# Start step of the differential-attention pipeline within the first block's slab schedule

A Trainium2 kernel in raw Bass, reviewed for correctness before it was run.

## The reference

~~~python
import math
import jax, jax.numpy as jnp
from jax import lax
import numpy as np
D_MODEL = 1024
BATCH = 1
SEQ = 256
DEPTH = 1
RET_HEADS = 8
RET_DK = 64
RET_DV = 128
RET_CHUNK = 128
DIFF_HEADS = 8
DIFF_DK = 64
DIFF_DV = 2 * DIFF_DK
Q_BLOCK = 128
EPS = 1e-6
RET_QK = RET_HEADS * RET_DK
RET_V = RET_HEADS * RET_DV
DIFF_QK = DIFF_HEADS * 2 * DIFF_DK
DIFF_V = DIFF_HEADS * DIFF_DV
IN_SPLITS = (RET_QK, RET_QK, RET_V, RET_V, DIFF_QK, DIFF_QK, DIFF_V, DIFF_V, D_MODEL, D_MODEL)
N_IN = 2 * RET_QK + 2 * RET_V + 2 * DIFF_QK + 2 * DIFF_V + 2 * D_MODEL
def rms_norm(x, g):
    xf = x.astype(jnp.float32)
    xf = xf * lax.rsqrt(jnp.mean(xf * xf, axis=-1, keepdims=True) + EPS)
    return xf * g.astype(jnp.float32)
def retention(q, k, v):
    B, S, H, dk = q.shape
    dv = v.shape[-1]
    C = RET_CHUNK
    n = S // C
    log_gamma = jnp.log1p(-jnp.exp2(-5.0 - jnp.arange(H, dtype=jnp.float32)))
    pos = jnp.arange(C, dtype=jnp.float32)
    rel = pos[:, None] - pos[None, :]
    inner_decay = jnp.where(rel >= 0, jnp.exp(jnp.maximum(rel, 0.0)[None] * log_gamma[:, None, None]), 0.0)
    q_decay = jnp.exp((pos + 1.0)[None] * log_gamma[:, None])
    k_decay = jnp.exp((C - 1.0 - pos)[None] * log_gamma[:, None])
    chunk_decay = jnp.exp(C * log_gamma)
    def to_chunks(t):
        return t.astype(jnp.float32).reshape(B, n, C, H, t.shape[-1]).transpose(1, 0, 3, 2, 4)
    qc = to_chunks(q)
    kc = to_chunks(k) * (dk ** -0.5)
    vc = to_chunks(v)
    def step(state, inp):
        qi, ki, vi = inp
        scores = jnp.einsum('bhnd,bhmd->bhnm', qi, ki) * inner_decay
        out = (jnp.einsum('bhnm,bhme->bhne', scores, vi)
               + jnp.einsum('bhnd,bhde->bhne', qi, state) * q_decay[..., None])
        state = (state * chunk_decay[:, None, None]
                 + jnp.einsum('bhmd,bhme->bhde', ki * k_decay[..., None], vi))
        return state, out
    state0 = jnp.zeros((B, H, dk, dv), jnp.float32)
    _, out = lax.scan(step, state0, (qc, kc, vc))
    return out.transpose(1, 0, 3, 2, 4).reshape(B, S, H, dv)
def diff_attention(q, k, v, lam):
    B, S, H, _, dk = q.shape
    slopes = jnp.exp2(-8.0 * jnp.arange(1, H + 1, dtype=jnp.float32) / H)
    q = q.astype(jnp.float32) * (dk ** -0.5)
    k = k.astype(jnp.float32)
    v = v.astype(jnp.float32)
    outs = []
    for i in range(S // Q_BLOCK):
        start, end = i * Q_BLOCK, (i + 1) * Q_BLOCK
        qb = q[:, start:end]
        kb = k[:, :end]
        vb = v[:, :end]
        dist = (jnp.arange(start, end)[:, None] - jnp.arange(end)[None, :]).astype(jnp.float32)
        s = jnp.einsum('bqhjd,bkhjd->bhjqk', qb, kb) - slopes[None, :, None, None, None] * dist
        s = jnp.where(dist >= 0, s, -jnp.inf)
        p = jax.nn.softmax(s, axis=-1)
        a = p[:, :, 0] - lam * p[:, :, 1]
        outs.append(jnp.einsum('bhqk,bkhe->bqhe', a, vb))
    return jnp.concatenate(outs, axis=1)
def first_inputs(seed: int = 0) -> dict:
    key = jax.random.key(seed)
    ks = jax.random.split(key, 15)
    f32 = jnp.float32
    n = lambda k, s: jax.random.normal(k, s, f32)
    return {
        "x": n(ks[0], (BATCH, SEQ, D_MODEL)),
        "norm_g": 1.0 + 0.02 * n(ks[1], (DEPTH, D_MODEL)),
        "w_in": n(ks[2], (DEPTH, D_MODEL, N_IN)) * D_MODEL ** -0.5,
        "ret_norm_g": 1.0 + 0.02 * n(ks[3], (DEPTH, RET_V)),
        "ret_w_o": n(ks[4], (DEPTH, RET_V, D_MODEL)) * RET_V ** -0.5,
        "diff_q_norm_g": 1.0 + 0.02 * n(ks[5], (DEPTH, DIFF_DK)),
        "diff_k_norm_g": 1.0 + 0.02 * n(ks[6], (DEPTH, DIFF_DK)),
        "diff_lq1": 0.1 * n(ks[7], (DEPTH, DIFF_DK)),
        "diff_lk1": 0.1 * n(ks[8], (DEPTH, DIFF_DK)),
        "diff_lq2": 0.1 * n(ks[9], (DEPTH, DIFF_DK)),
        "diff_lk2": 0.1 * n(ks[10], (DEPTH, DIFF_DK)),
        "diff_sub_norm_g": 1.0 + 0.02 * n(ks[11], (DEPTH, DIFF_V)),
        "diff_w_o": n(ks[12], (DEPTH, DIFF_V, D_MODEL)) * DIFF_V ** -0.5,
        "w_out": n(ks[13], (DEPTH, D_MODEL, D_MODEL)) * D_MODEL ** -0.5,
    }
def first_block(x, norm_g, w_in, ret_norm_g, ret_w_o, diff_q_norm_g, diff_k_norm_g,
              diff_lq1, diff_lk1, diff_lq2, diff_lk2, diff_sub_norm_g, diff_w_o, w_out):
    B, S, _ = x.shape
    split_idx = [int(v) for v in np.cumsum(IN_SPLITS)[:-1]]
    for l in range(DEPTH):
        h = rms_norm(x, norm_g[l]).astype(x.dtype)
        z = jnp.einsum('bsd,dn->bsn', h, w_in[l])
        (q_r, k_r, v_r, gate_r, q_d, k_d, v_d, gate_d,
         mg_r, mg_d) = jnp.split(z, split_idx, axis=-1)
        o_r = retention(q_r.reshape(B, S, RET_HEADS, RET_DK),
                        k_r.reshape(B, S, RET_HEADS, RET_DK),
                        v_r.reshape(B, S, RET_HEADS, RET_DV))
        o_r = rms_norm(o_r, ret_norm_g[l].reshape(RET_HEADS, RET_DV)).reshape(B, S, RET_V)
        o_r = (o_r * jax.nn.silu(gate_r.astype(jnp.float32))).astype(x.dtype)
        y_r = jnp.einsum('bse,ed->bsd', o_r, ret_w_o[l])
        lam_init = 0.8 - 0.6 * math.exp(-0.3 * l)
        lam = (jnp.exp(jnp.sum(diff_lq1[l].astype(jnp.float32) * diff_lk1[l].astype(jnp.float32)))
               - jnp.exp(jnp.sum(diff_lq2[l].astype(jnp.float32) * diff_lk2[l].astype(jnp.float32)))
               + lam_init)
        qd = rms_norm(q_d.reshape(B, S, DIFF_HEADS, 2, DIFF_DK), diff_q_norm_g[l])
        kd = rms_norm(k_d.reshape(B, S, DIFF_HEADS, 2, DIFF_DK), diff_k_norm_g[l])
        o_d = diff_attention(qd, kd, v_d.reshape(B, S, DIFF_HEADS, DIFF_DV), lam)
        o_d = rms_norm(o_d, diff_sub_norm_g[l].reshape(DIFF_HEADS, DIFF_DV)) * (1.0 - lam_init)
        o_d = (o_d.reshape(B, S, DIFF_V) * jax.nn.silu(gate_d.astype(jnp.float32))).astype(x.dtype)
        y_d = jnp.einsum('bse,ed->bsd', o_d, diff_w_o[l])
        m = jax.nn.sigmoid(mg_r) * y_r + jax.nn.sigmoid(mg_d) * y_d
        x = (x + jnp.einsum('bsd,de->bse', m, w_out[l])).astype(x.dtype)
    return x
DEPTH_2 = 2
N_A = DEPTH_2 // 2
N_B = DEPTH_2 - N_A
N_HEADS = 16
HEAD_DIM = D_MODEL // N_HEADS
D_FF = 2816
CONV_WIDTH = 31
RMS_EPS = 1e-6
LN_EPS = 1e-5
HALF_STEP = 0.5
def rms_norm_2(x, g):
    xf = x.astype(jnp.float32)
    y = xf * lax.rsqrt(jnp.mean(xf * xf, axis=-1, keepdims=True) + RMS_EPS)
    return (y * g.astype(jnp.float32)).astype(x.dtype)
def layer_norm(x, g, b):
    xf = x.astype(jnp.float32)
    mu = jnp.mean(xf, axis=-1, keepdims=True)
    xc = xf - mu
    var = jnp.mean(xc * xc, axis=-1, keepdims=True)
    y = xc * lax.rsqrt(var + LN_EPS) * g.astype(jnp.float32) + b.astype(jnp.float32)
    return y.astype(x.dtype)
def swiglu_ffn(x, w_gate, w_up, w_down):
    return (jax.nn.silu(x @ w_gate) * (x @ w_up)) @ w_down
def conformer_conv(x, w_pw1, b_pw1, w_dw, b_dw, ln_g, ln_b, w_pw2, b_pw2):
    h = x @ w_pw1 + b_pw1
    a, gate = jnp.split(h, 2, axis=-1)
    h = a * jax.nn.sigmoid(gate)
    h = lax.conv_general_dilated(
        h, w_dw[:, None, :].astype(h.dtype),
        window_strides=(1,), padding=[(CONV_WIDTH - 1, 0)],
        dimension_numbers=('NWC', 'WIO', 'NWC'),
        feature_group_count=D_MODEL) + b_dw
    h = jax.nn.silu(layer_norm(h, ln_g, ln_b))
    return h @ w_pw2 + b_pw2
def split_heads(t):
    b, s, _ = t.shape
    return t.reshape(b, s, N_HEADS, HEAD_DIM).transpose(0, 2, 1, 3)
def stick_breaking_attention(q, k, v):
    s_len = q.shape[2]
    scale = HEAD_DIM ** -0.5
    outs = []
    for blk in range(s_len // Q_BLOCK):
        start = blk * Q_BLOCK
        end = start + Q_BLOCK
        qb = q[:, :, start:end]
        kb = k[:, :, :end]
        vb = v[:, :, :end]
        z = jnp.einsum('bhqd,bhkd->bhqk', qb, kb, preferred_element_type=jnp.float32) * scale
        t_pos = jnp.arange(start, end)[:, None]
        s_pos = jnp.arange(end)[None, :]
        causal = s_pos < t_pos
        log_beta = jax.nn.log_sigmoid(z)
        log_one_minus = jnp.where(causal, jax.nn.log_sigmoid(-z), 0.0)
        log_remain = lax.cumsum(log_one_minus, axis=3, reverse=True) - log_one_minus
        weights = jnp.where(causal, jnp.exp(log_beta + log_remain), 0.0)
        outs.append(jnp.einsum('bhqk,bhkd->bhqd', weights.astype(vb.dtype), vb))
    return jnp.concatenate(outs, axis=2)
def second_inputs(seed: int = 0) -> dict:
    key = jax.random.key(seed)
    ks = jax.random.split(key, 32)
    f32 = jnp.float32
    def w(k, shape, fan_in):
        return jax.random.normal(k, shape, f32) * (fan_in ** -0.5)
    def gain(k, shape):
        return 1.0 + 0.02 * jax.random.normal(k, shape, f32)
    def bias(k, shape):
        return 0.01 * jax.random.normal(k, shape, f32)
    D, F = D_MODEL, D_FF
    return {
        "x": jax.random.normal(ks[0], (BATCH, SEQ, D), f32),
        "ffn1_norm": gain(ks[1], (DEPTH_2, D)),
        "ffn1_w_gate": w(ks[2], (DEPTH_2, D, F), D),
        "ffn1_w_up": w(ks[3], (DEPTH_2, D, F), D),
        "ffn1_w_down": w(ks[4], (DEPTH_2, F, D), F),
        "mix_norm": gain(ks[5], (DEPTH_2, D)),
        "ffn2_norm": gain(ks[6], (DEPTH_2, D)),
        "ffn2_w_gate": w(ks[7], (DEPTH_2, D, F), D),
        "ffn2_w_up": w(ks[8], (DEPTH_2, D, F), D),
        "ffn2_w_down": w(ks[9], (DEPTH_2, F, D), F),
        "conv_w_pw1": w(ks[10], (N_A, D, 2 * D), D),
        "conv_b_pw1": bias(ks[11], (N_A, 2 * D)),
        "conv_w_dw": w(ks[12], (N_A, CONV_WIDTH, D), CONV_WIDTH),
        "conv_b_dw": bias(ks[13], (N_A, D)),
        "conv_ln_g": gain(ks[14], (N_A, D)),
        "conv_ln_b": bias(ks[15], (N_A, D)),
        "conv_w_pw2": w(ks[16], (N_A, D, D), D),
        "conv_b_pw2": bias(ks[17], (N_A, D)),
        "kv_norm": gain(ks[18], (D,)),
        "w_kv": w(ks[19], (D, 2 * D), D),
        "attn_w_q": w(ks[20], (N_B, D, D), D),
        "attn_w_o": w(ks[21], (N_B, D, D), D),
        "final_norm": gain(ks[22], (D,)),
    }
def second_block(x, ffn1_norm, ffn1_w_gate, ffn1_w_up, ffn1_w_down, mix_norm,
              ffn2_norm, ffn2_w_gate, ffn2_w_up, ffn2_w_down,
              conv_w_pw1, conv_b_pw1, conv_w_dw, conv_b_dw, conv_ln_g, conv_ln_b,
              conv_w_pw2, conv_b_pw2, kv_norm, w_kv, attn_w_q, attn_w_o, final_norm):
    b, s, d = x.shape
    h = x
    k_shared = None
    v_shared = None
    for layer in range(DEPTH_2):
        h = h + HALF_STEP * swiglu_ffn(rms_norm_2(h, ffn1_norm[layer]),
                                       ffn1_w_gate[layer], ffn1_w_up[layer], ffn1_w_down[layer])
        u = rms_norm_2(h, mix_norm[layer])
        if layer < N_A:
            i = layer
            h = h + conformer_conv(u, conv_w_pw1[i], conv_b_pw1[i], conv_w_dw[i], conv_b_dw[i],
                                   conv_ln_g[i], conv_ln_b[i], conv_w_pw2[i], conv_b_pw2[i])
        else:
            i = layer - N_A
            q = split_heads(u @ attn_w_q[i])
            o = stick_breaking_attention(q, k_shared, v_shared)
            o = o.transpose(0, 2, 1, 3).reshape(b, s, d)
            h = h + o @ attn_w_o[i]
        h = h + HALF_STEP * swiglu_ffn(rms_norm_2(h, ffn2_norm[layer]),
                                       ffn2_w_gate[layer], ffn2_w_up[layer], ffn2_w_down[layer])
        if layer == N_A - 1:
            kv = rms_norm_2(h, kv_norm) @ w_kv
            k_flat, v_flat = jnp.split(kv, 2, axis=-1)
            k_shared = split_heads(k_flat)
            v_shared = split_heads(v_flat)
    return rms_norm_2(h, final_norm)
def setup_inputs(seed=0):
    out = dict(first_inputs(seed))
    for name, value in second_inputs(seed + 1).items():
        if name != "x":
            out[name + "_2"] = value
    return out
def reference(
    x, norm_g, w_in, ret_norm_g, ret_w_o, diff_q_norm_g, diff_k_norm_g, diff_lq1, diff_lk1,
    diff_lq2, diff_lk2, diff_sub_norm_g, diff_w_o, w_out, ffn1_norm_2, ffn1_w_gate_2,
    ffn1_w_up_2, ffn1_w_down_2, mix_norm_2, ffn2_norm_2, ffn2_w_gate_2, ffn2_w_up_2,
    ffn2_w_down_2, conv_w_pw1_2, conv_b_pw1_2, conv_w_dw_2, conv_b_dw_2, conv_ln_g_2,
    conv_ln_b_2, conv_w_pw2_2, conv_b_pw2_2, kv_norm_2, w_kv_2, attn_w_q_2, attn_w_o_2,
    final_norm_2,
):
    x = first_block(
        x, norm_g, w_in, ret_norm_g, ret_w_o, diff_q_norm_g, diff_k_norm_g, diff_lq1, diff_lk1,
        diff_lq2, diff_lk2, diff_sub_norm_g, diff_w_o, w_out,
    )
    return second_block(
        x, ffn1_norm_2, ffn1_w_gate_2, ffn1_w_up_2, ffn1_w_down_2, mix_norm_2, ffn2_norm_2,
        ffn2_w_gate_2, ffn2_w_up_2, ffn2_w_down_2, conv_w_pw1_2, conv_b_pw1_2, conv_w_dw_2,
        conv_b_dw_2, conv_ln_g_2, conv_ln_b_2, conv_w_pw2_2, conv_b_pw2_2, kv_norm_2, w_kv_2,
        attn_w_q_2, attn_w_o_2, final_norm_2,
    )
_drawn_inputs = setup_inputs
def setup_inputs(seed=0):
    import zlib
    import numpy as np
    out = dict(_drawn_inputs(seed))
    spreads = {}
    factors = {'ret_norm_g': 8.0,
     'diff_q_norm_g': 8.0,
     'diff_k_norm_g': 8.0,
     'diff_lq1': 200.0,
     'diff_lk1': 46.352,
     'diff_lq2': 8.0,
     'diff_lk2': 8.0,
     'diff_sub_norm_g': 8.0,
     'ffn1_norm_2': 5.305,
     'mix_norm_2': 4.666,
     'ffn2_norm_2': 6.256,
     'conv_b_pw1_2': 32.222,
     'conv_b_dw_2': 22.959,
     'conv_ln_g_2': 19.764,
     'conv_ln_b_2': 39.9,
     'conv_b_pw2_2': 28.198,
     'kv_norm_2': 18.5,
     'final_norm_2': 25.778}
    for name, (base, spread) in spreads.items():
        noise = np.random.default_rng([zlib.crc32(name.encode()), seed]).standard_normal(out[name].shape)
        drawn = base * np.exp(spread * noise) if base else spread * noise
        out[name] = __import__('jax').numpy.asarray(drawn.astype(out[name].dtype))
    for name, factor in factors.items():
        out[name] = (out[name] * factor).astype(out[name].dtype)
    return out
~~~

## The kernel before

This version passed the check below.

Parts that the change does not touch are left out, as marked.

~~~python
import math
from contextlib import ExitStack
import numpy as np
import concourse.bass as bass
from concourse import mybir
F32 = mybir.dt.float32
F32R = mybir.dt.float32r
ACT = mybir.ActivationFunctionType
ALU = mybir.AluOpType
AX = mybir.AxisListType
P = 128
T = 256
TT = T // P
D = 1024
KT = D // P
CW = 512
SLOTS = 4
AHEAD = 2
SLAB_K = 4
F = 2816
FW = CW // 2
FC = F // FW
FT = F // P
DOWN_SLABS = 2 * FT // SLAB_K
FFN_SLABS = 2 * FC + DOWN_SLABS
EPS, LN_EPS = 1e-6, 1e-5
TAPS = 31
RH, RDK, RDV = 8, 64, 128
DH, DDK = 8, 64
SH, SDK = 16, 64
SP = 3
CLAMP = 40.0
LOG_GAMMA = [math.log1p(-2.0 ** (-5 - i)) for i in range(RH)]
KV_ORDER = [(c + 2 * i, half) for i in range(2) for half in range(2) for c in range(2)]
LAM_INIT = 0.8 - 0.6
FIRST_CHUNKS = 24
QR, KR, VR, QD, KD, VD, GR, MR, GD, MD, WR, WD, WO = 0, 1, 2, 4, 6, 8, 10, 12, 14, 16, 18, 20, 22
W_IN_COLS = ([0, 512, 1024, 1536] + [3072, 3584, 4096, 4608, 5120, 5632] + [2048, 2560]
# ... lines 39 to 53 left out
PLACE, SLABS = places()
HIST = TAPS - 1
WINDOW = P + HIST
SPEC_A = P
SPEC_B = 3 * (WINDOW // 2 - 1) + 2 - SPEC_A
SPEC_COLS = 2 * P
# ... lines 60 to 69 left out
        table[:, r] = analyse(k, part, own)
        table[P - HIST:, SPEC_COLS + r] = analyse(k, part, np.arange(HIST))
        for q in range(4):
            table[32 * q:32 * q + TAPS, 2 * SPEC_COLS + r] = analyse(k, part, HIST - np.arange(TAPS))
        angle = 2 * np.pi * ((k * own) % WINDOW) / WINDOW
        co, si = np.cos(angle) / WINDOW, np.sin(angle) / WINDOW
        back = co if k in (0, WINDOW // 2) else 2 * {"re": co + si, "im": si - co, "sum": -si}[part]
        half, row = divmod(r, P)
        table[row, 3 * SPEC_COLS + half * P:3 * SPEC_COLS + (half + 1) * P] = back
    table[SPEC_B, 3 * SPEC_COLS + P:] = 1.0
    return table.astype(np.float32)
GAINS = ["norm_g", "ret_norm_g", "diff_sub_norm_g", "ffn1a", "ffn1b", "mixa", "mixb", "ffn2a", "ffn2b", "kv",
         "ln_g", "ln_b"]
GROW = {n: i * KT for i, n in enumerate(GAINS)}
NG = len(GAINS) * KT
RS_X, RS_F1A, RS_MIXA, RS_F2A, RS_KV, RS_MIXB, RS_F2B, RS_OUT = range(8)
def pair_order(n):
    order = [(0, 0), (1, 0), (0, 1), (1, 1)]
    for c in range(2, n):
        order += [(c, 0), (c, 1)]
    return order
def plain_order(n):
    return [(c, h) for c in range(n) for h in range(2)]
def build(nc, A, out):
    with ExitStack() as ctx:
        def sb(name, shape, dt=F32, to=ctx):
            return to.enter_context(nc.sbuf_tensor(name, shape, dt))
        def sem(name):
            return ctx.enter_context(nc.semaphore(name))
        raw = sb("raw", [P, SLOTS, SLAB_K * CW])
        whi = sb("whi", [P, SLOTS, SLAB_K * CW], F32R)
        wlo = sb("wlo", [P, SLOTS, SLAB_K * CW], F32R)
        h = sb("h", [P, TT, D])
        aT = sb("aT", [P, KT, 2, T], F32R)
        aT_hi, aT_lo = aT[:, :, 0, :], aT[:, :, 1, :]
        ident = sb("ident", [P, P])
        gain = sb("gain", [P, NG])
        mhalf = sb("mhalf", [P, 32])
        stats = sb("stats", [P, TT, 2, 6])
        rs = sb("rs", [P, 8, TT])
        rs_tmp = sb("rs_tmp", [P, 8, TT])
        rs_down = sb("rs_down", [P, 8, TT])
        rs_half = sb("rs_half", [P, TT])
        mv = sb("mv", [P, TT, 2])
        msq = sb("msq", [P, TT])
        dqk_g = sb("dqk_g", [P, 2])
        dqk_s = sb("dqk_s", [P, 2])
        sb("align", [P, 112])
        first = ExitStack()
        rowbuf = sb("rowbuf", [P, TT, D], to=first)
        rowbuf2 = sb("rowbuf2", [P, TT, D], to=first)
        qkT_d = sb("qkT_d", [P, 2 * DH, T], to=first)
        qk_r = sb("qk_r", [P, TT, D], to=first)
        v_r = sb("v_r", [P, TT, D], to=first)
        qkT_r = sb("qkT_r", [P, KT, T], to=first)
        bT_hi = sb("bT_hi", [P, KT, T], F32R, to=first)
        bT_lo = sb("bT_lo", [P, KT, T], F32R, to=first)
        prob = sb("prob", [P, 2, 3 * P], to=first)
        attw = sb("attw", [P, 3 * P], to=first)
        gain_rows = attw[:, 0:P]
        attT = sb("attT", [P, 2, 3 * P], to=first)
        rel = sb("rel", [P, T], to=first)
        headbias = sb("headbias", [P, 2, T], to=first)
        ss_r = sb("ss_r", [P, TT, RH], to=first)
        c_r = sb("c_r", [P, TT, RH], to=first)
        ss_d = sb("ss_d", [P, TT, DH], to=first)
        c_d = sb("c_d", [P, TT, DH], to=first)
        ss_qk = sb("ss_qk", [P, TT, 4, 8], to=first)
        r_qk = sb("r_qk", [P, TT, 4, 8], to=first)
        lvec = v_r[:, 0, 0:4 * DDK].rearrange("p (a d) -> p a d", d=DDK)
        lprod = sb("lprod", [P, DDK], to=first)
        lsum = sb("lsum", [P, 2], to=first)
        lpair = sb("lpair", [P, 2], to=first)
        lexp = sb("lexp", [P, 2], to=first)
        neglam = sb("neglam", [P, 1], to=first)
        mx = sb("mx", [P, 2, 4], to=first)
        nmx = sb("nmx", [P, 2, 4], to=first)
        psums = sb("psums", [P, 2, 4], to=first)
        rsums = sb("rsums", [P, 2, 4], to=first)
        squares = sb("squares", [P, CW], to=first)
        tanhs = squares
        gated = prob[:, :, :].rearrange("p a n -> p (a n)")[:, 0:CW]
        first.close()
        second = ExitStack()
        act_out = sb("act_out", [P, 2, FW // P, T], to=second)
        hid = sb("hid", [P, 2, FW // P, T], to=second)
        ones = sb("ones", [P, P], to=second)
        rdiag = sb("rdiag", [P, TT, P], to=second)
        rsb = sb("rsb", [P, T], to=second)
        hT_hi = sb("hT_hi", [P, FT, T], F32R, to=second)
        hT_lo = sb("hT_lo", [P, FT, T], F32R, to=second)
        kT = sb("kT", [P, KT, T], to=second)
        vS = sb("vS", [P, TT, D], to=second)
        g_out = sb("g_out", [P, D], to=second)
        low_part = sb("low_part", [P, 2, FW // P, T], to=second)
        second.close()
        conv = ExitStack()
        sb("conv_from", [P, 2 * 2 * TT * FW + P + TT * P + T], to=conv)
        u = sb("u", [P, TT, D], to=conv)
        spec = sb("spec", [P, 2, TT, D], to=conv)
        tap_spec = sb("tap_spec", [P, 2, D], to=conv)
        yn = sb("yn", [P, TT, D], to=conv)
        pre = sb("pre", [P, 2, TT, CW], to=conv)
        yT = pre[:, :, :, :].rearrange("p a b n -> p (a b n)").rearrange("p (k n) -> p k n", n=T)
        pbias = sb("pbias", [P, 4, CW], to=conv)
        b2 = sb("b2", [P, D], to=conv)
        table = sb("table", [P, 4 * SPEC_COLS], to=conv)
        taps = sb("taps", [P, D // 4], to=conv)
        ystat = sb("ystat", [P, TT, 2, 6], to=conv)
        ymv = sb("ymv", [P, TT, 2], to=conv)
        ydev = sb("ydev", [P, TT], to=conv)
        yrs = sb("yrs", [P, TT], to=conv)
        ln_eps = sb("ln_eps", [P, 1], to=conv)
        own_tokens = table[:, 0:SPEC_COLS]
        last_tokens = table[:, SPEC_COLS:2 * SPEC_COLS]
        of_taps = table[:, 2 * SPEC_COLS:3 * SPEC_COLS]
        back = table[:, 3 * SPEC_COLS:4 * SPEC_COLS]
        spectrum = nc.inline_tensor(spectrum_table(), name="spectrum").ap()
        conv.close()
        stick = ExitStack()
        sb("stick_from", [P, 2 * 2 * TT * FW + P + TT * P + T], to=stick)
        qT = sb("qT", [P, KT, T], to=stick)
        sp_raw = sb("sp_raw", [P, SP, 2, 3 * P], to=stick)
        sp = sb("sp", [P, SP, 2, 3 * P], to=stick)
        wexp = sb("wexp", [P, SP, 2, 3 * P], to=stick)
        cmask = sb("cmask", [P, 3 * P], to=stick)
        ntri = sb("ntri", [P, P], to=stick)
        nones = sb("nones", [P, P], to=stick)
        stick.close()
        acc_pair = [ctx.enter_context(nc.psum_tensor(f"acc{p}", [P, TT, CW], F32)) for p in range(2)]
        acc = [[pair[:, t, :] for t in range(TT)] for pair in acc_pair]
        tp_pair = ctx.enter_context(nc.psum_tensor("tp", [P, 2, CW], F32))
        tp = [tp_pair[:, i, :] for i in range(2)]
        att_pair = ctx.enter_context(nc.psum_tensor("att", [P, 2, CW], F32))
        att = [att_pair[:, i, :] for i in range(2)]
        spair = [att_pair, acc_pair[1], tp_pair]
        landed = [sem(f"slab_landed{i}") for i in range(SLOTS)]
        hi_ready = sem("hi_ready")
        lo_ready = sem("lo_ready")
        half_done = sem("half_done")
        acc_free = sem("acc_free")
        act_read = sem("act_read")
        rdiag_ready = sem("rms_diagonal_ready"); rsb_mm = sem("rms_spread"); rsb_ready = sem("rms_rows_ready")
        gate_ready = sem("gate_scaled"); low_copied = sem("low_products_copied"); rs_down_ready = sem("rs_halved")
        silu_made = sem("silu_made"); hid_ready = sem("hidden_ready")
        hid_hi = sem("hidden_high"); hid_lo = sem("hidden_low")
        tp_ready = sem("tp_ready")
        tp_hi = sem("tp_hi")
        tp_lo = sem("tp_lo")
        norm_g_landed = sem("norm_g_landed")
        gains_landed = sem("other_gains_landed")
        small_landed = sem("small_vectors_landed")
        x_landed = sem("x_landed")
        x_again = sem("x_again")
        conv_dma = sem("conv_dma")
        taps_landed = sem("taps_landed")
        gout_landed = sem("gout_landed")
        pool_ready = sem("pool_ready")
        gain_t = sem("gain_transposed")
        gain_ready = sem("gain_ready")
        stat_ready = sem("stat_ready")
        pool_step = sem("pool_step")
        dve_step = sem("dve_step")
        act_step = sem("act_step")
        rs_ready = sem("rs_ready")
        lexp_ready = sem("lexp_ready")
        lsum_ready = sem("lsum_ready")
        rt_fill = sem("ret_transposed"); rt_done = sem("ret_qk_copied")
        rb_ready = sem("decay_ready"); r_score = sem("ret_scored"); r_prob = sem("ret_decayed")
        r_out = sem("ret_multiplied"); r_done = sem("ret_read")
        cr_ready = sem("ret_scales_ready")
        qk_ss = sem("qk_summed"); qk_rs = sem("qk_scales_ready")
        dt_fill = sem("diff_transposed"); dt_done = sem("diff_qk_copied")
        db_ready = sem("alibi_ready"); d_score = sem("diff_scored"); d_max = sem("diff_maxed")
        d_exp = sem("diff_exped"); d_comb = sem("diff_combined"); d_tr = sem("diff_weights_transposed")
        d_trc = sem("diff_weights_copied"); d_out = sem("diff_multiplied"); d_done = sem("diff_read")
        cd_ready = sem("diff_scales_ready")
        od_ready = sem("diff_gated")
        glu_sig = sem("glu_sigmoided"); glu_done = sem("glu_multiplied")
        pad_ready = sem("constants_set")
        tap_mm = sem("taps_analysed"); tap_done = sem("tap_spectrum_copied")
        fwd_mm = sem("tokens_analysed"); prod_done = sem("spectra_multiplied"); inv_mm = sem("tokens_made_again")
        dev_ready = sem("deviation_ready"); yrs_ready = sem("inverse_deviation_ready"); ystat_ready = sem("conv_variance_ready")
        normed = sem("normed"); yn_tr = sem("normed_transposed"); siluc = sem("conv_silu")
        silh = sem("conv_high"); silo = sem("conv_split")
        pw2_early = sem("pw2_first_tokens"); pw2_left = sem("pw2_left_columns")
        s_score = sem("stick_scored"); s_min = sem("stick_clamped"); s_ln = sem("stick_ln")
        s_sp = sem("stick_softplus"); s_spm = sem("stick_masked"); s_cum = sem("stick_cumulated")
        s_exp = sem("stick_exped"); s_arg = sem("stick_log_weights"); s_pv = sem("stick_multiplied")
        s_hi = sem("stick_out_high"); s_lo = sem("stick_out_low")
        out_ready = sem("out_ready")
        out_landed = sem("out_landed")
        def ffn_pair(name, c, up):
            g = PLACE[name].g
            ring = [acc_pair[(g + 1) % 2], att_pair, acc_pair[g % 2]]
            return ring[(2 * (c - 1) + up) % 3]
        GAIN_STEP = 8
        LAM_STEP = 4
        RET0 = 9
        DTR0 = 18
        DIF0 = 22
        ORT = 34
        ODT = 36
        p1, p2a, pkv, pq, po = PLACE["pw1"], PLACE["pw2"], PLACE["kv"], PLACE["q"], PLACE["o"]
        FFNS = [("ffn1a", RS_F1A), ("ffn2a", RS_F2A), ("ffn1b", RS_KV), ("ffn2b", RS_F2B)]
        act_base, n = {}, 0
        for c in list(range(QD, QD + 4)) + list(range(GR, GR + 8)):
            act_base[c] = n
            n += 2
        SPREADS = ["ffn1a", "ffn2a", "kv", "q", "ffn2b"]
        def y_banks(t):
            return acc[(PLACE["pw1"].g + 1 + t) % 2]
        pw2_banks = [att, acc[(PLACE["pw1"].g + 1) % 2]]
        FFN_AT = {name: i for i, (name, _) in enumerate(FFNS)}
        block = ctx.enter_context(nc.Block())
        @block.sync
        def _(sp_):
            for t in range(TT):
                sp_.dma_start(h[:, t, :], A["x"][0, t * P:(t + 1) * P, :]).then_inc(x_landed, 16)
            def load(k, top, bottom, halves=2):
                if k >= SLOTS:
                    sp_.wait_ge(lo_ready, k - SLOTS + 1)
                for q, src in enumerate((top, bottom)):
                    dst = raw[:, k % SLOTS, :].rearrange("p (k n) -> p k n", n=CW)
                    dst = dst[:, 2 * q:2 * q + 2, :] if halves == 2 else dst[:, :, q * FW:(q + 1) * FW]
                    sp_.dma_start(dst, src).then_inc(landed[k % SLOTS], 16)
            def rows(w, kt, nkt, col, width=CW):
                return w[kt * P:(kt + nkt) * P, col].rearrange("(k p) n -> p k n", p=P)
            def square(k0, w, order):
                for s, (col, half) in enumerate(order):
                    cols = slice(col, col + CW)
                    load(k0 + s, rows(w, 4 * half, 2, cols), rows(w, 4 * half + 2, 2, cols))
            def gated_pair(k, wg, wu, col, half):
                load(k, rows(wg, 4 * half, 4, col), rows(wu, 4 * half, 4, col), halves=1)
            def ffn(name, wg, wu, wd):
                k0 = PLACE[name].k
                for s, (c, half) in enumerate(pair_order(FC)):
                    gated_pair(k0 + s, wg, wu, slice(c * FW, (c + 1) * FW), half)
                for s in range(DOWN_SLABS):
                    parts = []
                    for q in (2 * s, 2 * s + 1):
                        n, pair = divmod(q, FT // 2)
                        parts.append(rows(wd, 2 * pair, 2, slice(n * CW, (n + 1) * CW)))
                    load(k0 + 2 * FC + s, *parts)
            w_in = A["w_in"][0]
            start = pair_order(18)
            square(0, w_in, [(W_IN_COLS[c], half) for c, half in start[:4]])
            square(4, w_in, [(W_IN_COLS[c], half) for c, half in start[4:]])
            order2 = plain_order(2)
            square(2 * WR, A["ret_w_o"][0], [(c * CW, half) for c, half in order2])
            square(2 * WD, A["diff_w_o"][0], [(c * CW, half) for c, half in order2])
            square(2 * WO, A["w_out"][0], [(c * CW, half) for c, half in order2])
            def ffn_named(name, which, layer):
                ffn(name, A[f"{which}_w_gate_2"][layer], A[f"{which}_w_up_2"][layer], A[f"{which}_w_down_2"][layer])
            ffn_named("ffn1a", "ffn1", 0)
            pw1 = A["conv_w_pw1_2"][0]
            for s, (c, half) in enumerate(pair_order(4)):
                load(p1.k + s, rows(pw1, 4 * half, 4, slice(c * FW, (c + 1) * FW)),
                     rows(pw1, 4 * half, 4, slice(D + c * FW, D + (c + 1) * FW)), halves=1)
            square(p2a.k, A["conv_w_pw2_2"][0], [(c * CW, half) for c, half in pair_order(2)])
            ffn_named("ffn2a", "ffn2", 0)
            square(pkv.k, A["w_kv_2"], [(c * CW, half) for c, half in KV_ORDER])
            ffn_named("ffn1b", "ffn1", 1)
            square(pq.k, A["attn_w_q_2"][0], [(c * CW, half) for c, half in pair_order(2)])
            square(po.k, A["attn_w_o_2"][0], [(c * CW, half) for c, half in pair_order(2)])
            ffn_named("ffn2b", "ffn2", 1)
            for t in range(TT):
                for n in range(2):
                    cols = slice(n * CW, (n + 1) * CW)
                    sp_.wait_ge(out_ready, 2 * t + n + 1)
                    sp_.dma_start(out[0, t * P:(t + 1) * P, cols], h[:, t, cols]).then_inc(out_landed, 16)
            sp_.wait_ge(out_landed, 16 * 2 * TT)
        @block.gpsimd
        def _(pool):
            steps = [0]
            def own(ins):
                steps[0] += 1
                ins.then_inc(pool_step, 1)
                pool.wait_ge(pool_step, steps[0])
            own(nc.gpsimd.memset(ident[:, :], 0.0))
            nc.gpsimd.affine_select(out=ident[:, :], in_=ident[:, :], compare_op=ALU.not_equal, fill=1.0,
                                    base=0, pattern=[[-1, P]], channel_multiplier=1).then_inc(pool_ready, 1)
            own(nc.gpsimd.memset(mhalf[:, :], -0.5))
            own(nc.gpsimd.iota(rel[:, :], pattern=[[1, T]], base=0, channel_multiplier=-1,
                               allow_small_or_imprecise_dtypes=True))
            nc.gpsimd.affine_select(out=rel[:, :], in_=rel[:, :], compare_op=ALU.is_ge, fill=1e9,
                                    base=0, pattern=[[1, T]], channel_multiplier=-1).then_inc(pool_ready, 1)
            def rsqrt(dst, src, tmp, scale, eps, done):
                own(nc.gpsimd.tensor_scalar(tmp, src, scale, eps, ALU.mult, ALU.add))
                e = mhalf[:, 0:math.prod(dst.shape[1:])]
                if len(dst.shape) == 3:
                    e = e.rearrange("p (a b) -> p a b", b=dst.shape[2])
                nc.gpsimd.tensor_tensor(dst, tmp, e, ALU.pow).then_inc(done, 1)
            def residual_rs(use):
                pool.wait_ge(stat_ready, use + 1)
                rsqrt(rs[:, use, :], rs_tmp[:, use, :], rs_tmp[:, use, :], 1.0, EPS, rs_ready)
                pool.wait_ge(rs_ready, use + 1)
                nc.gpsimd.tensor_scalar(rs_down[:, use, :], rs[:, use, :], 0.5, None, ALU.mult)\
                    .then_inc(rs_down_ready, 1)
            residual_rs(RS_X)
            pool.wait_ge(rs_ready, 1)
            own(nc.gpsimd.tensor_scalar(rs_half[:, :], rs[:, RS_X, :], 0.5, None, ALU.mult))
            for i, v in enumerate((A["diff_q_norm_g"][0], A["diff_k_norm_g"][0])):
                for j in range(2):
                    pool.dma_start(dqk_g[j * DDK:(j + 1) * DDK, i:i + 1],
                                   v.rearrange("(p a) -> p a", a=1)).then_inc(small_landed, 16)
            for i, name in enumerate(("diff_lq1", "diff_lk1", "diff_lq2", "diff_lk2")):
                pool.dma_start(lvec[:, i, :], A[name][0:1, :].to_broadcast([P, DDK])).then_inc(small_landed, 16)
            one = {"ret_norm_g": A["ret_norm_g"][0],
                   "diff_sub_norm_g": A["diff_sub_norm_g"][0],
                   "ffn1a": A["ffn1_norm_2"][0], "ffn1b": A["ffn1_norm_2"][1], "mixa": A["mix_norm_2"][0],
                   "mixb": A["mix_norm_2"][1], "ffn2a": A["ffn2_norm_2"][0], "ffn2b": A["ffn2_norm_2"][1],
                   "kv": A["kv_norm_2"]}
            one |= {"ln_g": A["conv_ln_g_2"][0], "ln_b": A["conv_ln_b_2"][0]}
            for name in GAINS[1:]:
                pool.dma_start(gain_rows[GROW[name]:GROW[name] + KT, :],
                              one[name].rearrange("(k p) -> k p", p=P)).then_inc(gains_landed, 16)
            for c in range(4):
                for t in range(TT):
                    pool.wait_ge(qk_ss, 2 * c + t + 1)
                    rsqrt(r_qk[:, t, c, :], ss_qk[:, t, c, :], ss_qk[:, t, c, :], 1.0 / DDK, EPS, qk_rs)
                if c == 3:
                    pool.wait_ge(r_done, RH)
                    rsqrt(c_r[:, :, :], ss_r[:, :, :], ss_r[:, :, :], 1.0 / RDV, EPS, pool_step)
                    steps[0] += 1
                    pool.wait_ge(pool_step, steps[0])
                    for t in range(TT):
                        nc.gpsimd.tensor_scalar(c_r[:, t, :], c_r[:, t, :], rs_half[:, t:t + 1], None,
                                                ALU.mult).then_inc(cr_ready, 1)
            pool.wait_ge(rb_ready, RH)
            own(nc.gpsimd.iota(rel[:, :], pattern=[[1, T]], base=-P, channel_multiplier=-1,
                               allow_small_or_imprecise_dtypes=True))
            own(nc.gpsimd.affine_select(out=rel[:, :], in_=rel[:, :], compare_op=ALU.is_ge, fill=-1e34,
                                        base=P, pattern=[[-1, T]], channel_multiplier=1))
            for i in range(DH):
                if i >= 2:
                    pool.wait_ge(d_max, i - 1)
                else:
                    pool.wait_ge(r_prob, RH)
                nc.gpsimd.tensor_scalar(headbias[:, i % 2, :], rel[:, :], 2.0 ** (-8.0 * (i + 1) / DH), None,
                                        ALU.mult).then_inc(db_ready, 1)
            pool.wait_ge(d_done, DH)
            rsqrt(c_d[:, :, :], ss_d[:, :, :], ss_d[:, :, :], 1.0 / (2 * DDK), EPS, pool_step)
            steps[0] += 1
            pool.wait_ge(pool_step, steps[0])
            for t in range(TT):
                nc.gpsimd.tensor_scalar(c_d[:, t, :], c_d[:, t, :], rs_half[:, t:t + 1], 1.0 - LAM_INIT,
                                        ALU.mult, ALU.mult).then_inc(cd_ready, 1)
            pool.wait_ge(tp_ready, 16)
            for t in range(TT):
                pool.dma_start(h[:, t, :], A["x"][0, t * P:(t + 1) * P, :]).then_inc(x_again, 16)
            residual_rs(RS_F1A)
            nc.gpsimd.memset(ones[:, :], 1.0).then_inc(pool_ready, 1)
            pool.wait_ge(half_done, 2 * p1.k)
            pool.dma_start(pbias[:, :, 0:FW], A["conv_b_pw1_2"][0:1, 0:D].rearrange("a (c n) -> a c n", n=FW)
                           .to_broadcast([P, 4, FW])).then_inc(conv_dma, 16)
            pool.dma_start(pbias[:, :, FW:CW], A["conv_b_pw1_2"][0:1, D:2 * D].rearrange("a (c n) -> a c n", n=FW)
                           .to_broadcast([P, 4, FW])).then_inc(conv_dma, 16)
            pool.dma_start(table[:, :], spectrum).then_inc(taps_landed, 16)
            for q in range(4):
                pool.dma_start(taps[32 * q:32 * q + TAPS, :], A["conv_w_dw_2"][0][:, q * (D // 4):(q + 1) * (D // 4)])\
                    .then_inc(taps_landed, 16)
            pool.dma_start(b2[:, :], A["conv_b_pw2_2"][0:1, :].to_broadcast([P, D])).then_inc(conv_dma, 16)
            for t in range(TT):
                pool.dma_start(spec[SPEC_B:SPEC_B + 1, 1, t, :], A["conv_b_dw_2"][0:1, :]).then_inc(taps_landed, 16)
            nc.gpsimd.memset(ln_eps[:, :], LN_EPS).then_inc(pad_ready, 1)
            residual_rs(RS_MIXA)
            pool.wait_ge(ystat_ready, 2)
            own(nc.gpsimd.tensor_scalar(ydev[:, 1:2], ymv[:, 1, 1:2], 1.0, LN_EPS, ALU.mult, ALU.add))
            nc.gpsimd.tensor_tensor(yrs[:, 1:2], ydev[:, 1:2], mhalf[:, 0:1], ALU.pow).then_inc(yrs_ready, 1)
            residual_rs(RS_F2A)
            residual_rs(RS_KV)
            residual_rs(RS_MIXB)
            pool.wait_ge(half_done, 2 * pq.k)
            own(nc.gpsimd.memset(ntri[:, :], -1.0))
            nc.gpsimd.affine_select(out=ntri[:, :], in_=ntri[:, :], compare_op=ALU.is_ge, fill=0.0,
                                    base=0, pattern=[[-1, P]], channel_multiplier=1).then_inc(pad_ready, 1)
            def causal(dst, src, fill):
                pick = lambda v: v.rearrange("p (a n) -> p a n", n=P)[:, 0:3:2, :]
                return nc.gpsimd.affine_select(out=pick(dst), in_=pick(src), compare_op=ALU.is_gt, fill=fill,
                                               base=0, pattern=[[0, 2], [1, P]], channel_multiplier=-1)
            own(nc.gpsimd.memset(cmask[:, :], 0.0))
            own(causal(cmask[:, :], cmask[:, :], -1e30))
            nc.gpsimd.memset(nones[:, :], -1.0).then_inc(pad_ready, 1)
            for i in range(SH // 2):
                pool.wait_ge(s_sp, i + 1)
                for e in range(2):
                    causal(sp[:, i % SP, e, :], sp[:, i % SP, e, :], 0.0).then_inc(s_spm, 1)
            residual_rs(RS_F2B)
            pool.dma_start(g_out[:, :], A["final_norm_2"].rearrange("(a n) -> a n", a=1)
                           .to_broadcast([P, D])).then_inc(gout_landed, 16)
            for t in range(TT):
                pool.wait_ge(stat_ready, RS_OUT + t + 1)
                tile = rs_tmp[:, RS_OUT, t:t + 1]
                rsqrt(rs[:, RS_OUT, t:t + 1], tile, tile, 1.0, EPS, rs_ready)
        @block.tensor
        def _(pe):
            mm_ = nc.tensor.matmul
            def natural(Tx, kt, t):
                return Tx[:, kt, t * P:(t + 1) * P]
            def part(banks, Th, Tl, slot, pos, kts, t, first_, last_, tokens=natural, split=None):
# ... lines 471 to 615 left out
            for s, (c, half) in enumerate(first_order):
# ... lines 617 to 660 left out
                if DTR0 <= s < DTR0 + 4:
                    for e in range(2):
# ... lines 663 to 674 left out
                        last.then_inc(dt_fill, 1)
                if DIF0 <= s < DIF0 + DH:
                    i = s - DIF0
                    if i == 0:
                        pe.wait_ge(dt_done, 8)
                    else:
                        pe.wait_ge(d_max, i)
                    for j in range(2):
# ... lines 683 to 685 left out
                        mm_(att[j][:, P:3 * P], qh[:, P:T], kh[:, :], start=True, stop=True).then_inc(d_score, 1)
                if DIF0 < s <= DIF0 + DH:
                    i = s - DIF0 - 1
                    pe.wait_ge(d_comb, i + 1)
                    if i >= 1:
# ... lines 691 to 696 left out
                    last.then_inc(d_tr, 1)
                if DIF0 + 1 < s <= DIF0 + DH + 1:
                    i = s - DIF0 - 2
                    pe.wait_ge(d_trc, i + 1)
                    if i == 0:
# ... lines 702 to 895 left out
        def _(act):
            A_ = nc.scalar.activation
# ... lines 898 to 927 left out
            for s in range(2 * FIRST_CHUNKS):
# ... lines 929 to 963 left out
                if DTR0 < s <= DTR0 + 4:
                    for e in range(2):
                        i = 2 * (s - DTR0 - 1) + e
                        act.wait_ge(dt_fill, i + 1)
                        A_(qkT_d[:, 2 * i:2 * i + 2, :], att[i % 2][:, :].rearrange("p (k n) -> p k n", n=T), ACT.Copy,
                           scale=dqk_s[:, i // 4:i // 4 + 1]).then_inc(dt_done, 1)
                if DIF0 + 1 < s <= DIF0 + DH + 1:
                    i = s - DIF0 - 2
                    act.wait_ge(d_tr, i + 1)
                    if i >= 2:
# ... lines 974 to 992 left out
                if s == LAM_STEP:
                    act.wait_ge(lsum_ready, 1)
                    A_(lexp[:, :], lpair[:, :], ACT.Exp).then_inc(lexp_ready, 1)
                if DIF0 < s <= DIF0 + DH:
                    i = s - DIF0 - 1
                    act.wait_ge(d_max, i + 1)
                    for j in range(2):
# ... lines 1000 to 1004 left out
                    last.then_inc(d_exp, 1)
                if DIF0 + 2 < s <= DIF0 + DH + 2:
                    i = s - DIF0 - 3
                    act.wait_ge(d_out, i + 1)
                    A_(rowbuf[:, :, i * P:(i + 1) * P], tp[1][:, 0:T].rearrange("p (t n) -> p t n", n=P), ACT.Copy)
# ... lines 1010 to 1133 left out
        def _(dve):
            V = nc.vector
# ... lines 1136 to 1203 left out
            for s in range(2 * FIRST_CHUNKS):
# ... lines 1205 to 1217 left out
                for c in range(GR, GR + 8):
                    if s == 2 * c + 2:
                        cols = slice((c % 2) * CW, (c % 2 + 1) * CW)
                        for t in range(TT):
                            dve.wait_ge(act_read, act_base[c] + t + 1)
                            if c in (MR, MR + 1, MD, MD + 1):
# ... lines 1224 to 1226 left out
                                continue
                            if c < MR and s > DIF0 + 1:
                                dve.wait_ge(d_comb, s - DIF0 - 1)
                            dst = gated if c < MR else v_r[:, t, cols]
                            V.scalar_tensor_tensor(dst, tanhs[:, :], 1.0, acc[c % 2][t][:, :], ALU.add, ALU.mult)\
# ... lines 1232 to 1240 left out
                if RET0 < s <= RET0 + RH:
# ... lines 1242 to 1248 left out
                    V.scalar_tensor_tensor(attT[:, i % 2, T:3 * P], att[i % 2][:, T:3 * P], RDK ** -0.5,
                                           headbias[:, i % 2, 0:P], ALU.mult, ALU.mult).then_inc(r_prob, 1)
                if DIF0 < s <= DIF0 + DH:
                    i = s - DIF0 - 1
                    dve.wait_ge(d_score, 2 * i + 2)
                    dve.wait_ge(db_ready, i + 1)
# ... lines 1255 to 1315 left out
                for c in range(QD, QD + 4):
                    if s == 2 * c + 2:
                        dst = rowbuf if c < KD else rowbuf2
                        for t in range(TT):
                            dve.wait_ge(qk_rs, 2 * (c - QD) + t + 1)
                            V.scalar_tensor_tensor(heads8(dst[:, t, (c % 2) * CW:(c % 2 + 1) * CW]),
                                                   heads8(acc[c % 2][t][:, :]), rs[:, RS_X, t:t + 1],
                                                   r_qk[:, t, c - QD, :].unsqueeze(2).to_broadcast([P, 8, DDK]),
                                                   ALU.mult, ALU.mult).then_inc(acc_free, 1)
                if DIF0 < s <= DIF0 + DH:
                    i = s - DIF0 - 1
                    dve.wait_ge(d_exp, i + 1)
                    step(V.reciprocal(rsums[:, i % 2, :], psums[:, i % 2, :]))
# ... lines 1329 to 1342 left out
                    last.then_inc(d_comb, 1)
                if DIF0 + DH + 4 <= s < DIF0 + DH + 4 + TT:
                    t = s - (DIF0 + DH + 4)
                    dve.wait_ge(cd_ready, TT)
                    for i in range(DH):
# ... lines 1348 to 1648 left out
_INS = ["x", "norm_g", "w_in", "ret_norm_g", "ret_w_o", "diff_q_norm_g", "diff_k_norm_g", "diff_lq1", "diff_lk1",
# ... lines 1650 to 1654 left out
def kernel(**inputs):
# ... lines 1656 to 1661 left out
    for name in _INS:
        a = _np.ascontiguousarray(inputs[name])
        arrays[f"in_{name}_dram"] = a
        aps[name] = nc.dram_tensor(f"in_{name}_dram", a.shape, _mybir.dt.from_np(a.dtype), kind="ExternalInput").ap()
    y = nc.dram_tensor("out_0_dram", (1, T, D), _mybir.dt.float32, kind="ExternalOutput").ap()
# ... lines 1667 to 1670 left out
~~~

## The change

The first block interleaves retention, differential attention and the output transposes with a stream of 48 weight slabs, each stage pinned to slab steps by constants. This version starts differential attention two steps later, at step 24 instead of 22, so that its scores, softmax, weight transposes and value products sit further from the q/k transposes and the retention gating. Every stage written relative to `DIF0` moves with it on the tensor, scalar and vector engines. The output transpose steps `ORT` and `ODT` stay where they are.

~~~diff
--- before.py
+++ after.py
@@ -266,9 +266,9 @@
         GAIN_STEP = 8
         LAM_STEP = 4
         RET0 = 9
         DTR0 = 18
-        DIF0 = 22
+        DIF0 = 24
         ORT = 34
         ODT = 36
         p1, p2a, pkv, pq, po = PLACE["pw1"], PLACE["pw2"], PLACE["kv"], PLACE["q"], PLACE["o"]
         FFNS = [("ffn1a", RS_F1A), ("ffn2a", RS_F2A), ("ffn1b", RS_KV), ("ffn2b", RS_F2B)]
~~~

## The check

The check is the build for the chip, then a run in the instruction-level simulator with its race detector on. The run must end, and the outputs must be finite and agree with the reference within bounds. The ways it can end:

A. it passes
B. a data race: two accesses to the same memory (SBUF, PSUM or DRAM) that nothing orders, a PSUM bank conflict among them
C. a semaphore race: a wait that different increments can meet, or an increment or clear that is not ordered with a wait and can change what the wait sees
D. deadlock or hang: instructions wait on each other for ever, whether the build finds the cycle, the simulator stops, or the run times out
E. NaN or inf turns up in an output or on the way
F. wrong values: finite, but they differ from the reference by more than the check allows
G. a read of memory that was never written or still holds another tile's data, or an access out of bounds
H. the build refuses the kernel: no space, an operand or instruction that the hardware rules do not allow, or a check of the builder such as low-precision accumulation
I. the chip stops the program with an error

## The review, before the run

All stages written with `DIF0` shift together. With `DIF0 = 24` and `DH = 8`:
- PE scores run at steps 24–31, weight transposes at 25–32 and value products at 26–33.
- ACT exponentials run at 25–32, and its copies out of `tp[1]` at 27–34.
- DVE maxima and combines run at 25–32.
- DVE output gating, `DIF0 + DH + 4 <= s < DIF0 + DH + 4 + TT`, moves from steps 34 and 35 to 36 and 37.

`ORT = 34` and `ODT = 36` are literals and do not move.

**Relative counts.** `d_score`, `d_max`, `d_exp`, `d_comb`, `d_tr`, `d_trc`, `d_out` and `d_done` are indexed by head, so trips and totals are unchanged. Pool waits on `d_max`, `r_prob` and `d_done` without using `DIF0`. Safe.

**`prob` against `gated`.** `gated` aliases `prob` and is written at steps 22 and 24 (chunks 10 and 11). The guard `s > DIF0 + 1` was true at step 24 and is now false. Nothing is lost: head 0's exponential waits for `d_max` 1, which DVE produces at step 25 after its step-24 gating. Safe.

**`qkT_d`, `rowbuf`, `att`.** The q/k transposes run at 18–21 on PE and are copied at 19–22 on ACT. PE still waits `dt_done, 8` before head 0. The extra gap only helps.

**`v_r` as the gate.** DVE writes chunks 14 and 15 into `v_r` at steps 30 and 32, before output gating at 36, and between them stands its wait for head 7's `d_exp`, which ACT gives only after DVE's `d_max` 8, issued after those writes. Safe.

**`tp[1]`.** Head 7's product is now issued by PE at 33 and read by ACT at 34, the step where `ORT` starts. Previously the read was at 32, two steps clear. A `d_done, DH` wait before the `ORT` fill would cover this; that code is not shown. If ordering came only from slab waits, this would be a race. If ACT's own step 34 waits for an `ORT` fill before it copies head 7, it would be a cycle.

**`od_ready` against `ODT`: the least trusted place.** Before, DVE finished both token tiles at steps 34 and 35, and PE began transposing the gated rows at 36. Producer steps were strictly below the consumer step. Now DVE produces tile 0 at step 36 and tile 1 at step 37, while PE still asks for them at 36.

The q/k transposes fill a bank with two k-tiles over all `T = 256` tokens (`rearrange("p (k n) -> p k n", n=T)`). If the `ODT` fills have that layout, even the first needs both tiles, so PE stops in step 36 until DVE reaches the gating code of step 37.

DVE must also produce the low half of the transposed operand, with ACT producing the high half, chained through `tp_ready`, `tp_hi` and `tp_lo`. Elsewhere consumers run one step after PE (`DTR0 < s <= DTR0 + 4`), so these copies would fall at step 37, or 36 if same-step.

The output gating is late in the DVE body, after the maxima, the chunk reads and the combines. If the low copy comes earlier in that body, this cycle closes:
- DVE waits for the high copy;
- ACT waits for `tp_ready`;
- PE waits for `od_ready` 2;
- DVE cannot reach tile 1.

ACT can close it too, if it stops on `tp_ready` before making a `hi_ready` that DVE needs before tile 1.

The slab ring does not itself block. A slab split two steps ahead at step 37 is slab 39, which reuses slab 35's slot, and slab 35 is finished before PE reaches step 36's extra work.

The schedule survives if fills are per token tile and copied one step later, or if DVE's copies stand after its gating and ACT does not block first. The shown lines do not settle this, but `ODT` was exactly the first step after both tiles, which suggests a required distance.

**Numerics, shapes, space.** No operand, tile or formula changes. Values cannot change unless ordering breaks, and allocation is identical.

Chances: A 0.23, B 0.11, C 0.02, D 0.58, E 0.01, F 0.03, G 0.01, H 0.01, I 0.00.

Forecast: D

## The result

The version deadlocked.

~~~text
DeadlockException: Deadlock detected!
simulate(): machine quiescent with 21 timeline(s) still parked — deadlock:
  core 0 I-10213: parked on SemWait { wait: SyncWait { sync_type: semaphore, id: 120, ant_name: Some("tp_hi"), wait_mode: sem_ge_imm, wait_value: Some(9), wait_reg: None }, receive_overhead_ns: 7 }
  core 0 I-10214: parked on DeviceAcquire { device: Engine { engine: DVE, component: WAIT_STAGE }, role: OTHER, parts: DeviceParts { mask: 65535, mode: 0 } }
  core 0 I-10216: parked on DeviceAcquire { device: Engine { engine: DVE, component: WAIT_STAGE }, role: OTHER, parts: DeviceParts { mask: 65535, mode: 0 } }
  core 0 I-10217: parked on DeviceAcquire { device: Engine { engine: DVE, component: WAIT_STAGE }, role: OTHER, parts: DeviceParts { mask: 65535, mode: 0 } }
  core 0 I-10219: parked on DeviceAcquire { device: Engine { engine: DVE, component: WAIT_STAGE }, role: OTHER, parts: DeviceParts { mask: 65535, mode: 0 } }
  core 0 I-10221: parked on DeviceAcquire { device: Engine { engine: DVE, component: WAIT_STAGE }, role: OTHER, parts: DeviceParts { mask: 65535, mode: 0 } }
  core 0 I-10222: parked on DeviceAcquire { device: Engine { engine: DVE, component: WAIT_STAGE }, role: OTHER, parts: DeviceParts { mask: 65535, mode: 0 } }
  core 0 I-10223: parked on DeviceAcquire { device: Engine { engine: DVE, component: WAIT_STAGE }, role: OTHER, parts: DeviceParts { mask: 65535, mode: 0 } }
  core 0 I-10224: parked on DeviceAcquire { device: Engine { engine: DVE, component: WAIT_STAGE }, role: OTHER, parts: DeviceParts { mask: 65535, mode: 0 } }
  core 0 I-10228: parked on DeviceAcquire { device: Engine { engine: DVE, component: ISSUE_QUEUE }, role: OTHER, parts: DeviceParts { mask: 65535, mode: 0 } }
  core 0 I-180: parked on SemWait { wait: SyncWait { sync_type: semaphore, id: 105, ant_name: Some("lo_ready"), wait_mode: sem_ge_imm, wait_value: Some(40), wait_reg: None }, receive_overhead_ns: 0 }
  core 0 I-2145: parked on SemWait { wait: SyncWait { sync_type: semaphore, id: 162, ant_name: Some("diff_gated"), wait_mode: sem_ge_imm, wait_value: Some(2), wait_reg: None }, receive_overhead_ns: 12 }
  core 0 I-795: parked on SemWait { wait: SyncWait { sync_type: semaphore, id: 119, ant_name: Some("tp_ready"), wait_mode: sem_ge_imm, wait_value: Some(16), wait_reg: None }, receive_overhead_ns: 8 }
  core 0 I-8574: parked on SemWait { wait: SyncWait { sync_type: semaphore, id: 119, ant_name: Some("tp_ready"), wait_mode: sem_ge_imm, wait_value: Some(9), wait_reg: None }, receive_overhe
~~~

## The repair

A later version passed the same check. Against the failing version:

~~~diff
--- before.py
+++ after.py
@@ -263,19 +263,19 @@
             g = PLACE[name].g
             ring = [acc_pair[(g + 1) % 2], att_pair, acc_pair[g % 2]]
             return ring[(2 * (c - 1) + up) % 3]
         GAIN_STEP = 8
         LAM_STEP = 4
         RET0 = 9
         DTR0 = 18
         DIF0 = 24
         ORT = 34
-        ODT = 36
+        ODT = 38
         p1, p2a, pkv, pq, po = PLACE["pw1"], PLACE["pw2"], PLACE["kv"], PLACE["q"], PLACE["o"]
         FFNS = [("ffn1a", RS_F1A), ("ffn2a", RS_F2A), ("ffn1b", RS_KV), ("ffn2b", RS_F2B)]
         act_base, n = {}, 0
         for c in list(range(QD, QD + 4)) + list(range(GR, GR + 8)):
             act_base[c] = n
             n += 2
         SPREADS = ["ffn1a", "ffn2a", "kv", "q", "ffn2b"]
         def y_banks(t):
             return acc[(PLACE["pw1"].g + 1 + t) % 2]
~~~

## Why

**The fault.** One constant moved and a partner stayed. DVE gates the differential-attention output under

`if DIF0 + DH + 4 <= s < DIF0 + DH + 4 + TT:`

with `t = s - (DIF0 + DH + 4)`. With `DIF0 = 22`, `DH = 8` and `TT = 2`, tile 0 falls at step 34 and tile 1 at step 35. With `DIF0 = 24` they fall at 36 and 37. `ODT = 36`, the transpose stage that consumes the gated rows, did not move. The last producer step went from one before the consumer to one after it.

**Who is parked.**
- DVE: I-10213 waits for `tp_hi` 9. The next nine entries are parked on the DVE wait stage and issue queue.
- PE: I-2145 waits for `diff_gated` 2, which is `od_ready`. The printed sync and gpsimd programs never wait on it, DVE is parked elsewhere, and the number lies between the gpsimd and I-8574 entries, as the tensor block does in the source.
- ACT: I-8574 waits for `tp_ready` 9.
- gpsimd: I-795 waits for 16, from `pool.wait_ge(tp_ready, 16)`.
- sync: I-180 waits for `lo_ready` 40. By `k - SLOTS + 1` that is slab 43.

**The cycle, in code order.** On PE the wait for `od_ready` 2 stands before the ninth `tp_ready` increment. On ACT the wait for that increment stands before the ninth `tp_hi`. On DVE the wait for `tp_hi` 9 stands before the gating of tile 1 at step 37, which supplies the second `od_ready`. So PE waits for DVE, DVE for ACT, and ACT for PE. The gpsimd and sync entries are held up behind this cycle: nothing in it needs slab 43, which is later than any slab these steps use.

The lines that make `tp_ready`, `tp_hi` and `od_ready` are left out. Their place in each program is inferred from the semaphores' names, the engines parked and the repair.

**The repair.** `ODT = 38` is the only changed line. The last gating step is 37, so the consumer is again one step behind it, as 35 and 36 were. PE now asks for the gated tiles in step 38. With the copies tied to the transposes, DVE reaches the `tp_hi` wait only after it has issued both gating trips, so the cycle has no last edge. This is a cure: it restores the order that the program needs and removes no wait.

`DIF0 = 24` stays in the passing version, so the later start was not wrong in itself. `ORT = 34` also stays. Head 7's copy out of `tp[1]` at step 34, the same step as `ORT`, was therefore neither a race that the check reports nor part of the cycle.

**What is not settled.** The evidence does not show whether DVE was parked in step 36 or early in step 37, or whether `od_ready` stood at 0 or 1. It does not show how the eight earlier `tp_ready` increments divide among stages. It does not show whether `ODT = 37` would do; that was not run. Returning `DIF0` to 22 gives the version that passed before.

## On a chip

The chip would most likely hang as well: each engine runs its own in-order program, and the cycle consists of semaphore waits in the kernel's code, not of a rule of the checker. The Trainium skill's page on debugging hangs names an unsatisfiable set of semaphore waits as a cause of kernel hangs, with the run ending in an execution timeout; this was not run on a chip.

## The review in hindsight

The review was right. The deciding step was to compute the ranges of stages written with `DIF0`, the output gating among them, and set them against the literals: "DVE produces tile 0 at step 36 and tile 1 at step 37, while PE still asks for them at 36." It then asked what DVE must do between those two steps and inferred that it also waits for ACT's high copies. Its three-way list (DVE on the high copy, ACT on `tp_ready`, PE on `od_ready` 2) matches the parked waits. The alternative through `hi_ready` does not match what DVE was parked on.

The review said openly that the shown lines do not settle the order inside the DVE body, and it left 0.23 for a pass. The suspicion about `tp[1]` and `ORT = 34` turned out harmless, since the repaired version keeps both and passes. There is no real flaw in the argument.

## What to carry to other kernels

When a pipeline is placed by step constants, moving one means computing the first and last step of every stage that depends on it and comparing each with the constants that did not move. Where a consumer's step is no longer after the producer's last step, follow what the producing engine must wait for in between: if it also evacuates or splits the consumer's output, its in-order program can close a cycle. A semaphore between producer and consumer protects the data but does not prevent that cycle. Unchanged counts of increments and waits do not show that the order is possible.
